# A change to a kernel

A Trainium2 kernel in Tile. Each change is traced through the code before it is run; then its result is given, and at the end why.

## The inputs

From the reference program:

~~~python
D_MODEL = 1024
BATCH = 1
SEQ = 256
DEPTH = 1
MLA_HEADS = 8
MLA_Q_RANK = 384
MLA_KV_RANK = 256
MLA_NOPE = 64
MLA_ROPE = 32
MLA_V = 64
ROPE_BASE = 10000.0
DIFF_HEADS = 4
DIFF_D = 64
IN_SPLITS = (MLA_Q_RANK, MLA_KV_RANK, MLA_ROPE,
             2 * DIFF_HEADS * DIFF_D, 2 * DIFF_HEADS * DIFF_D, DIFF_HEADS * 2 * DIFF_D)
IN_WIDTH = sum(IN_SPLITS)
IN_OFFSETS = tuple(int(v) for v in np.cumsum(IN_SPLITS)[:-1])
REL_BUCKETS = 32
REL_MAX_DIST = 128
MEM_LEN = 256
MEM_HEADS = 4
MEM_HEAD_DIM = D_MODEL // MEM_HEADS
D_FF = 2816
Q_BLOCK = 128
ALPHA = (2.0 * DEPTH) ** 0.25
BETA = (8.0 * DEPTH) ** -0.25
LN_EPS = 1e-5
RMS_EPS = 1e-6
DEPTH_2 = 2
HEAD_DIM = 64
N_HEADS = D_MODEL // HEAD_DIM
HEADS_A = (N_HEADS * 3) // 8
HEADS_B = N_HEADS // 4
HEADS_C = N_HEADS - HEADS_A - HEADS_B
D_A = HEADS_A * HEAD_DIM
D_B = HEADS_B * HEAD_DIM
D_C = HEADS_C * HEAD_DIM
D_MIX = D_A + D_B + D_C
D_PROJ = 2 * D_A + 2 * D_B + 3 * D_C
CONV_A_WIDTH = 31
CONV_C_WIDTH = 3
def setup_inputs(seed=0):
    out = dict(first_inputs(seed))
    for name, value in second_inputs(seed + 1).items():
        if name != "x":
            out[name + "_2"] = value
    for name, value in third_inputs(seed + 2).items():
        if name != "x":
            out[name + "_3"] = value
    return out
def setup_inputs(seed=0):
    import zlib
    import numpy as np
    out = dict(_drawn_inputs(seed))
    spreads = {}
    factors = {'q_norm_g': 8.0,
     'kv_norm_g': 8.0,
     'lam_q1': 3.017,
     'lam_k1': 4.56,
     'lam_q2': 2.973,
     'lam_k2': 4.108,
     'diff_norm_g': 3.338,
     'b_gate': 4.084,
     'norm1_g_3': 8.0,
     'q_norm_g_3': 8.0,
     'k_norm_g_3': 8.0,
     'conv_b_3': 8.0,
     'd_skip_3': 200.0,
     'ssd_norm_g_3': 8.0,
     'norm2_g_3': 8.0,
     'w_peer_q_3': 3.755,
     'peer_keys1_3': 3.769,
     'peer_keys2_3': 3.819,
     'peer_u_3': 4.098,
     'peer_v_3': 3.735}
    for name, (base, spread) in spreads.items():
        noise = np.random.default_rng([zlib.crc32(name.encode()), seed]).standard_normal(out[name].shape)
        drawn = base * np.exp(spread * noise) if base else spread * noise
        out[name] = __import__('jax').numpy.asarray(drawn.astype(out[name].dtype))
    for name, factor in factors.items():
        out[name] = (out[name] * factor).astype(out[name].dtype)
    return out
~~~

## The kernel

This version passes the check below. Parts that the changes do not touch are left out, as marked.

~~~python
import math
from contextlib import ExitStack
import numpy as np
import concourse.bass as bass
from concourse import mybir
F32 = mybir.dt.float32
F32R = mybir.dt.float32r
BF16 = mybir.dt.bfloat16
U32 = mybir.dt.uint32
AF = mybir.ActivationFunctionType
OP = mybir.AluOpType
AX = mybir.AxisListType
# ... lines 13 to 23 left out
        self.K, self.k, self.at = K, k, 0.0
    def __call__(self, us):
        self.at = max(self.at, self.K.now - 3000) + us * self.k
# ... lines 27 to 38 left out
    def __init__(self, hi, lo, ready=False):
# ... lines 40 to 47 left out
    def at(self, k, s=slice(None)):
        return self.p[0][:, k, s], self.p[1][:, k, s]
class LayerNorm:
    def __init__(self, K, xs, i, a, eps, T=True):
        self.K, self.xs, self.i, self.a, self.eps, self.T = K, xs, i, a, eps, T
        self.ys, self.xT = [], None
    def load(self):
        K = self.K
        self.g = K.bcast(2 * self.i, 1024, "lg", K.big, bufs=1)
        self.b = K.bcast(2 * self.i + 1, 1024, "lb", K.big, bufs=1)
    def fin(self, t, acc):
# ... lines 59 to 63 left out
        for n in range(2):
            c = slice(n * 512, n * 512 + 512)
            nc.vector.scalar_tensor_tensor(r[:, c], self.xs[t][:, c], self.a, acc[n], op0=OP.mult, op1=OP.add)
            nc.vector.bn_stats(st[:, n], r[:, c])
        mv, rs = K.ln_rs(st, 2, self.eps)
        y = K.t([128, 1024], f"x{t}", K.xp)
        for n in range(2):
            c = slice(n * 512, n * 512 + 512)
            nc.vector.scalar_tensor_tensor(y[:, c], r[:, c], mv[:, 0:1], self.g[:, c], op0=OP.subtract, op1=OP.mult)
        for n in range(2):
            c = slice(n * 512, n * 512 + 512)
            nc.vector.scalar_tensor_tensor(y[:, c], y[:, c], rs[:, :1], self.b[:, c], op0=OP.mult, op1=OP.add)
        self.ys.append(y)
        if self.T:
            K.spawn(K.tchain(y, t, self.xT), L_LN)
class Gated:
    def __init__(self, K, ya):
        self.K, self.ya, self.xT = K, ya, None
# ... lines 82 to 99 left out
class RmsNorm:
    def __init__(self, K, xs, row, half=False, final=None, last=False, spill=None):
        self.K, self.xs, self.row, self.half, self.final, self.last, self.spill = K, xs, row, half, final, last, spill
    def load(self):
        K = self.K
# ... lines 105 to 107 left out
    def fin(self, t, acc):
# ... lines 109 to 111 left out
        for n in range(2):
            c = slice(n * 512, n * 512 + 512)
            if self.half:
                K.nc.vector.scalar_tensor_tensor(x[:, c], acc[n], 0.5, x[:, c], op0=OP.mult, op1=OP.add)
            else:
                K.nc.vector.tensor_tensor(x[:, c], acc[n], x[:, c], op=OP.add)
        lat = L_RMS
        if self.final is not None:
            lat += L_RMS
            rs = K.rms_rs(x)
            for n in range(2):
                c = slice(n * 512, n * 512 + 512)
                K.nc.vector.scalar_tensor_tensor(x[:, c], x[:, c], rs, self.gf[:, c], op0=OP.mult, op1=OP.mult)
# ... lines 125 to 127 left out
class Kern:
    def __init__(self, tc, A):
        self.tc, self.nc, self.A = tc, tc.nc, A
        self.now, self.tasks = 0.0, []
        self.made, self.coming = {}, []
# ... lines 133 to 152 left out
    def spawn(self, gen, wait=None):
        self.tasks.append([self.cond(wait), gen])
# ... lines 155 to 185 left out
    def pool(self, ctx, name, bufs, **kw):
        return ctx.enter_context(self.tc.tile_pool(name=name, bufs=bufs, **kw))
    def open_base(self, ctx):
        self.const = self.pool(ctx, "const", 1)
        self.sm = self.pool(ctx, "sm", 2)
        self.xt0 = self.pool(ctx, "xt0", 1)
        self.flip = 0
        self.ps = self.pool(ctx, "ps", 8, space=PSUM)
        nc = self.nc
        self.ident = self.const.tile([128, 128], F32, name="ident")
        nc.gpsimd.memset(self.ident, 0.0)
        nc.gpsimd.affine_select(out=self.ident, in_=self.ident, compare_op=OP.not_equal, fill=1.0, base=0,
                                pattern=[[-1, 128]], channel_multiplier=1)
# ... lines 199 to 205 stand in the diff
        self.base = self.wh, self.wl
        self.rings = [self.base]
    def more_weights(self, ctx, n, share=False):
        w = self.pool(ctx, "w2h", n), self.pool(ctx, "w2l", n)
        if share:
            self.rings = [self.base, w]
            ctx.callback(setattr, self, "rings", [self.base])
        return w
# ... lines 214 to 217 left out
    def W(self, src, kg, cb, pool=None, eng=None):
        nc = self.nc
        key = src.tensor.name, src.offset
        if key in self.made:
            return self.made.pop(key)
        n = kg * cb
        if pool is None:
            pool = self.rings[0]
            self.rings = self.rings[1:] + [pool]
        wh, wl = pool
        eng = eng or self.one
        raw = self.wr.tile([128, 2048], F32, name="wraw", tag="wraw")
        nc.sync.dma_start(raw[:, :n], src)
        kk = max(1, 1024 // cb)
        parts = []
        for i, k0 in enumerate(range(0, kg, kk)):
            m = min(kk, kg - k0) * cb
            h = wh.tile([128, 1024], F32R, name="whi", tag="whi")
            l = wl.tile([128, 1024], F32R, name="wlo", tag="wlo")
            r = raw[:, k0 * cb:k0 * cb + m]
            nc.scalar.activation(h[:, :m], r, AF.Copy)
            eng[i % len(eng)].tensor_tensor(l[:, :m], r, h[:, :m].bitcast(F32), op=OP.subtract)
            parts.append((h, l))
        def get(k, c0=0, c1=cb):
            h, l = parts[k // kk]
            o = (k % kk) * cb
            return h[:, o + c0:o + c1], l[:, o + c0:o + c1]
        return get
    def ahead(self):
        for src, kg, cb in self.coming:
            self.made[src.tensor.name, src.offset] = self.W(src, kg, cb, self.base)
        self.coming = []
# ... lines 250 to 253 left out
    def hl(self, src, hi, lo, eng=None):
        self.nc.scalar.activation(hi, src, AF.Copy)
        (eng or self.nc.vector).tensor_tensor(lo, src, hi.bitcast(F32), op=OP.subtract)
    def fm256(self, xT, w, kt=8, ncol=2):
        p = self.bank([128, 2, 256])
        for b in range(ncol):
            for k in range(kt):
# ... lines 261 to 268 stand in the diff
        for k in range(kt):
            self.mm3(p[:, :cb], xT.at(k, ts(t)), ws[k // kg](k % kg), k == 0, k == kt - 1)
        return p
# ... lines 272 to 277 left out
    def rstd(self, ms, n, scale, eps, tag="rs"):
        v = self.t([128, 32], tag + "e")
        r = self.t([128, 32], tag)
        self.nc.gpsimd.tensor_scalar(v[:, :n], ms, scale, eps, op0=OP.mult, op1=OP.add)
        self.nc.gpsimd.tensor_tensor(r[:, :n], v[:, :n], self.nhalf[:, :n], op=OP.pow)
        return r
    def ln_rs(self, st, nb, eps):
        mv = self.t([128, 2], "mv")
        self.nc.vector.bn_aggr(mv, st[:, :nb])
        return mv, self.rstd(mv[:, 1:2], 1, 1.0, eps)
# ... lines 288 to 291 left out
    def new_xT(self, last=False):
        self.flip = 0 if last else 1 - self.flip
        xt = self.xt1 if self.flip else self.xt0
        return XT(xt.tile([128, 8, 256], F32R, name="xh", tag="xh"),
                  xt.tile([128, 8, 256], F32R, name="xl", tag="xl"))
    def to_T(self, h, n, t, xT, k0=0):
# ... lines 298 to 310 left out
    def rms_rs(self, x):
# ... lines 312 to 319 left out
        nc.gpsimd.tensor_scalar(v, ms[:, 0:1], ms[:, 1:2], 1e-6, op0=OP.add, op1=OP.add)
        nc.gpsimd.tensor_tensor(r, v, self.nhalf[:, :1], op=OP.pow)
        return r
    def rms_to_T(self, x, t, g, xT, lat):
        rs = self.rms_rs(x)
        h = self.t([128, 1024], "hn", self.big)
        for j in range(2):
            c = slice(j * 512, j * 512 + 512)
            self.nc.vector.scalar_tensor_tensor(h[:, c], x[:, c], rs, g[:, c], op0=OP.mult, op1=OP.mult)
        self.spawn(self.tchain(h, t, xT), lat)
# ... lines 330 to 336 stand in the diff
        NF, TM, TAIL = 11, 2, 3
        acc = [[None, None], [None, None]]
        def weights(f, pool=None, eng=None):
            return [self.W(A[n][lead + (0, f)], 8, 256, pool, eng) for n in (n1, n3)]
# ... lines 341 to 353 left out
        pools = self.base, self.w2
        ws = [weights(0, pools[0])]
        for t in range(2):
            yield xT.ev[t]
            for f in range(TM):
                if f == len(ws):
                    ws.append(weights(f, pools[f], self.two))
                p = self.bank([128, 2, 256])
                for i, w in enumerate(ws[f]):
# ... lines 363 to 365 left out
                self.spawn(turn(glu(p), t, hs[f]), L_GLU)
# ... lines 367 to 381 left out
        def down(fs):
            ws = {f: self.W(A[n2][lead + (f, 0)], 2, 1024, self.w2) for f in fs}
# ... lines 384 to 390 left out
            for t in range(2):
                for part in (fs[:-1], fs[-1:]) if last and t == 0 else (fs,):
                    for n in range(2):
                        for f in part:
                            yield hs[f].ev[t]
                            for b in range(2):
                                self.mm3(acc[t][n], hs[f].at(b, ts(t)), ws[f](b, n * 512, n * 512 + 512),
# ... lines 398 to 403 left out
        for f in range(TM, NF):
            hs.append((yield from up(f)))
# ... lines 406 to 410 left out
    def softmax(self, S, nh, nk, scale):
# ... lines 412 to 416 left out
        for h in range(nh):
            nc.scalar.activation(S[:, h, :nk], S[:, h, :nk], AF.Exp, bias=nm[:, h:h + 1], scale=scale,
# ... lines 419 to 421 left out
    def scores4(self, t, nk, pool, mm, evac, halves=False):
# ... lines 423 to 428 left out
        for sl in sets:
            hs = range(4)[sl]
            banks.append(self.bank([128, len(hs), nk]))
# ... lines 432 to 447 left out
    def block1(self):
        nc, A = self.nc, self.A
        xT = self.new_xT()
# ... lines 451 to 456 left out
            yield
        self.spawn(late(), 20000)
        n = LayerNorm(self, xs, 0, 2.0 * ALPHA, 4e-5)
# ... lines 460 to 482 stand in the diff
        raw = self.wr.tile([128, 2048], F32, name="wraw", tag="wraw")
        self.nc.sync.dma_start(raw, src)
        r = raw.rearrange("p (k c) -> p k c", k=8)
# ... lines 486 to 490 left out
    def mixer1(self, xT, prep):
        nc, A = self.nc, self.A
        mm = nc.tensor.matmul
        with ExitStack() as ctx:
# ... lines 495 to 501 stand in the diff
            gd = self.bcast(9, 128, "gd", m1)
            nc.vector.tensor_scalar(gd, gd, 0.8, None, op0=OP.mult)
            bg = m1.tile([128, 16], F32, name="bg")
# ... lines 505 to 520 left out
                self.to_T(cn, 5, t, cT)
                self.done(cT.ev[t], L_HL)
            ws = []
            for t in range(2):
# ... lines 525 to 531 stand in the diff
                        self.mm3(p, xT.at(k, ts(t)), ws[j][k // 3](k % 3), k == 0, k == 7)
# ... lines 533 to 540 stand in the diff
                dst = (qd if c < 2 else kd)[:, 2 * (c % 2):2 * (c % 2) + 2]
                nc.scalar.activation(dst, p, AF.Copy)
            vd = [m1.tile([128, 512], F32, name=f"vd{t}") for t in range(2)]
            ws = self.tm_w("w_in_v", 0)
            for t in range(2):
                p = self.tm_t(xT, ws, t)
                nc.scalar.activation(vd[t], p, AF.Copy)
                yield
            qT = m1.tile([96, 8, 256], F32, name="qT")
            kT = m1.tile([96, 8, 256], F32, name="kT")
            vm = [m1.tile([128, 8, 64], F32, name=f"vm{t}") for t in range(2)]
            qt = [self.t([128, 8, 96], f"qt{t}", a1) for t in range(2)]
            kt = [self.t([128, 8, 96], f"kt{t}", a1) for t in range(2)]
# ... lines 554 to 571 left out
            for t in range(2):
                kr = ca[t][:, None, 640:672]
                a, b = rope(kr, t, 1)
                nc.vector.tensor_tensor(kt[t][:, :, 64:], a.to_broadcast([128, 8, 32]), b.to_broadcast([128, 8, 32]),
                                        op=OP.add)
            yield cT.ev
            for j in range(2):
                w = self.W(A["w_q_b"][0, j], 3, 384)
                for t in range(2):
# ... lines 581 to 586 left out
                    if j == 1:
                        a, b = rope(qt[t][:, :, 64:], t, 8)
                        nc.vector.tensor_tensor(qt[t][:, :, 64:], a, b, op=OP.add)
                        self.spawn(turn(qt[t], qT, t), 3000)
            for j in range(2):
                w = self.W(A["w_kv_b"][0, j], 2, 512)
                for t in range(2):
# ... lines 594 to 597 left out
                    nc.scalar.activation(kt[t][:, 4 * j:4 * j + 4, :64], p[:, :, :64], AF.Copy)
                    nc.scalar.activation(vm[t][:, 4 * j:4 * j + 4], p[:, :, 64:], AF.Copy)
                    yield
                    if j == 1:
                        self.spawn(turn(kt[t], kT, t), 1500)
            yield lambda: left.n == 4
            pA.close()
            b1 = self.pool(ctx, "b1", 1)
            self.sp = self.pool(ctx, "sp", 3)
            mask = b1.tile([128, 256], F32, name="mask")
# ... lines 608 to 614 stand in the diff
            nlam = prep["nlam"]
            S3, pv1 = Sem(3), Sem(1)
            oT = XT(b1.tile([128, 4, 256], F32R, name="oTh"), b1.tile([128, 4, 256], F32R, name="oTl"))
            sc = 96 ** -0.5
            def latent_attn(g):
                P = []
                for t in range(2):
# ... lines 622 to 625 left out
                    def evac(S, p, sl, hs):
                        nc.vector.scalar_tensor_tensor(S[:, sl, :nk], p, sc,
                                                       mk[:, None, :].to_broadcast([128, len(hs), nk]),
                                                       op0=OP.mult, op1=OP.add)
# ... lines 630 to 634 left out
                    P.append(S)
# ... lines 636 to 641 left out
            odT = XT(b1.tile([128, 4, 256], F32R, name="odTh"), b1.tile([128, 4, 256], F32R, name="odTl"))
            ods = {}
            def diff_attn(t, g):
                nk = 128 * (t + 1)
                def score(p, h):
                    b = slice(64 * (h % 2), 64 * (h % 2) + 64)
                    j = 2 * g + h // 2
                    self.mm(p, qd[b, j, ts(t)], kd[b, j, :nk], True, True)
                def evac(S, p, sl, hs):
                    nc.vector.scalar_tensor_tensor(S[:, sl, :nk], p, 0.125,
                                                   bias[:, 4 * g:4 * g + 4, 256 - nk:][:, sl], op0=OP.mult, op1=OP.add)
# ... lines 653 to 655 left out
                for i in range(2):
# ... lines 657 to 659 left out
                    nc.vector.scalar_tensor_tensor(S[:, 2 * i, :nk], S[:, 2 * i, :nk], rc[:, 2 * i:2 * i + 1],
                                                   S[:, 2 * i + 1, :nk], op0=OP.mult, op1=OP.add)
# ... lines 662 to 666 left out
                for i in range(2):
# ... lines 668 to 672 left out
                    qs.append(q)
# ... lines 674 to 682 left out
                o = self.t([128, 4, 128], "od", b1)
# ... lines 684 to 688 left out
                rs = self.rstd(ms, 4, 1.0 / 128, 1e-6)
                for hd in range(4):
                    nc.vector.scalar_tensor_tensor(o[:, hd], o[:, hd], rs[:, hd:hd + 1], gd, op0=OP.mult, op1=OP.mult)
# ... lines 692 to 694 left out
            for t in range(2):
                for g in range(2):
                    self.spawn(diff_attn(t, g))
            for g in range(2):
                self.spawn(latent_attn(g))
            gate = b1.tile([128, 8, 256], F32, name="gate")
            g2 = [self.t([128, 1024], "hn", self.big).rearrange("p (j c) -> p j c", j=4) for _ in range(2)]
            gates = [gate[:, j] for j in range(8)] + [g[:, j] for g in g2 for j in range(4)]
            for c in range(8):
                w = self.W(A["w_gate"][0, c], 8, 256)
                p = yield from self.fm256(xT, w)
                for b in range(2):
                    j = 2 * c + b
                    nc.scalar.activation(gates[j], p[:, b], AF.Tanh, bias=bg[:, j:j + 1], scale=0.5)
                    nc.vector.tensor_scalar(gates[j], gates[j], 0.5, 0.5, op0=OP.mult, op1=OP.add)
            mixT = self.new_xT()
            for cb in range(2):
                wd = self.W(A["w_up_diff"][0, cb], 4, 512)
                wm = self.W(A["w_up_mla"][0, cb], 4, 512)
                ps = [self.bank([128, 2, 256]) for _ in range(4)]
                for i, w, src in ((1, wd, odT), (0, wm, oT)):
                    yield src.ev
                    for f in range(4):
                        for k in range(4):
                            self.mm3(ps[f][:, i], w(k, f * 128, f * 128 + 128), src.at(k), k == 0, k == 3)
                        if i == 0:
                            j = 4 * cb + f
                            a = self.t([128, 2, 256], "ga", b1, bufs=1)
                            nc.vector.tensor_tensor(a[:, 0], gates[j], ps[f][:, 0], op=OP.mult)
                            nc.vector.tensor_tensor(a[:, 1], gates[8 + j], ps[f][:, 1], op=OP.mult)
                            nc.vector.tensor_tensor(a[:, 0], a[:, 0], a[:, 1], op=OP.add)
# ... lines 726 to 730 left out
    def causal_out(self, P, v, oT, j, Ssem, lock):
# ... lines 732 to 736 left out
        for h in range(4):
            if h > 1:
                pv(h - 2)
            q.append(self.causal_pT(P[0][:, h], P[1][:, h], self.sp))
# ... lines 741 to 749 left out
    def out_proj(self, xT, name, nxt, n=6):
        with ExitStack() as ctx:
            w2 = self.more_weights(ctx, n)
            yield from self.out_proj_(xT, name, nxt, [self.base] + [w2 if n > 2 * i else self.base for i in range(3)])
    def out_proj_(self, xT, name, nxt, pools):
        nxt.load()
        acc = [[self.bank([128, 512]) for _ in range(2)] for _ in range(2)]
        for grp in ([0], [1], [2, 3]):
            ws = [self.W(self.A[name][kp, 0], 2, 1024, pools[kp]) for kp in grp]
            if grp[-1] == 3:
                self.ahead()
            for t in range(2):
                yield xT.ev[t]
                for n in range(2):
                    for kp, w in zip(grp, ws):
# ... lines 765 to 773 left out
    def prepare(self, prep):
# ... lines 775 to 781 left out
        nc.vector.tensor_reduce(s[:, :2], pr, axis=AX.X, op=OP.add)
        nc.scalar.activation(s[:, 2:4], s[:, 0:2], AF.Exp)
        r = self.t([128, 1], "nlam", self.const)
        nc.vector.tensor_tensor(r, s[:, 3:4], s[:, 2:3], op=OP.subtract)
        nc.vector.tensor_scalar(r, r, -(0.8 - 0.6 * math.exp(0.0)), None, op0=OP.add)
# ... lines 787 to 808 left out
    def mem_attn(self, xT, mp):
        nc, A = self.nc, self.A
# ... lines 811 to 814 left out
        for name, src, dst in (("mem_w_k", mT, kT), ("mem_w_q", xT, qT)):
            for c in range(4):
                w = self.W(A[name][0, c], 8, 256)
                yield src.ev
                p = yield from self.fm256(src, w)
# ... lines 820 to 836 left out
        for t in range(2):
            self.spawn(attn(t), 1500)
        for j in range(2):
            ws = self.tm_w("mem_w_v", j)
            for t in range(2):
                p = self.tm_t(mT, ws, t)
# ... lines 843 to 854 left out
        for h in range(4):
# ... lines 856 to 861 left out
            qs.append(q)
# ... lines 863 to 865 left out
        for e in oT.ev:
            self.done(e, L_HL)
        return oT
# ... lines 869 to 884 stand in the diff
    def mixer2(self, xT, l, nxt):
        nc, A = self.nc, self.A
        c0 = 16 + l * 111
        col = lambda i, j=None: self.cols[:, c0 + i:c0 + (i + 1 if j is None else j)]
# ... lines 889 to 895 stand in the diff
            nc.sync.dma_start(ws, A["w_sT_2"][l])
            nc.gpsimd.affine_select(out=ws, in_=ws, compare_op=OP.is_ge, fill=0.0, base=0,
                                    pattern=[[0, 4], [1, 128]], channel_multiplier=-1)
            bs = m.tile([128, 4], F32, name="bs")
            nc.sync.dma_start(bs, A["b_sT_2"][l])
            gb = self.bcast(19 + l, 512, "gb", m)
            def spatial(t, pb):
                u = self.t([128, 512], "bu", m2)
# ... lines 904 to 912 stand in the diff
                    self.mm(p[:, h], ws[:, h], v[:, h * 64:h * 64 + 64], True, True)
                o = self.t([128, 256], "bo", m2)
                for h in range(4):
                    c = slice(h * 64, h * 64 + 64)
                    nc.vector.scalar_tensor_tensor(o[:, c], p[:, h], bs[:, h:h + 1], u[:, c], op0=OP.add, op1=OP.mult)
# ... lines 918 to 932 stand in the diff
                    src = av[:, j, k:k + 256]
                    if k == 0:
                        nc.vector.tensor_scalar(cv[:, j], src, wk, col(93 + j), op0=OP.mult, op1=OP.add)
                    else:
                        nc.vector.scalar_tensor_tensor(cv[:, j], src, wk, cv[:, j], op0=OP.mult, op1=OP.add)
# ... lines 938 to 940 left out
            def norm_a(t):
# ... lines 942 to 945 left out
                mv, rs = self.ln_stats(pf, 384, 1e-5)
                y = self.t([128, 384], "ay", m2)
                nc.vector.tensor_scalar(y, pf, mv[:, 0:1], rs[:, :1], op0=OP.subtract, op1=OP.mult)
# ... lines 949 to 952 left out
                y = self.t([128, 384], "ay", m2).rearrange("p (j c) -> p j c", j=3)
                for j in range(3):
                    nc.scalar.activation(y[:, j], p[:, j], AF.Silu, scale=col(96 + j), bias=col(99 + j))
# ... lines 956 to 964 stand in the diff
                nc.scalar.activation(hv, p[:, 0], AF.Copy, scale=0.5)
                nc.vector.scalar_tensor_tensor(av[:, j, 30:], th, 1.0, hv, op0=OP.add, op1=OP.mult)
                self.spawn(taps(j))
            for t in range(2):
                self.spawn(norm_a(t), lambda: left.n == 3)
            self.spawn(spatial(1, self.tm_t(xT, wb, 1)))
# ... lines 971 to 973 left out
            for j in range(3):
                w = self.W(A["w_in_cx_2"][l, 0, j], 8, 256, eng=ge)
                p = yield from self.fm256(xT, w)
# ... lines 977 to 979 left out
            for j0, n in ((0, 2), (2, 1)):
                w = self.W(A[f"w_in_cb{n}_2"][l, 0, 0], 8, 128 * n, eng=ge)
                p = yield from self.fm256(xT, w, ncol=n)
                for i in range(n):
# ... lines 984 to 986 left out
                    for k in (1, 2):
                        nc.vector.scalar_tensor_tensor(x, cc[:, j, k:k + 256], col(102 + 3 * j + k), x,
                                                       op0=OP.mult, op1=OP.add)
# ... lines 990 to 995 left out
            for grp, pool in (((3, 4), self.base), ((5, 6), self.base), ((7, 0, 1, 2), wx)):
                ws = [self.W(A["w_out_2"][l, k, 0], 1, 1024, pool, ge) for k in grp]
                if pool is wx:
                    self.ahead()
                for t in range(2):
                    for n in range(2):
                        for k, w in zip(grp, ws):
# ... lines 1003 to 1009 left out
    def block3(self, xs, xT):
        nc, A = self.nc, self.A
        xd = self.tc.dram_tile([256, 1024], F32, name="xres")
        with ExitStack() as ctx:
# ... lines 1014 to 1023 left out
            for t in range(2):
                for n in range(2):
                    c = slice(n * 512, n * 512 + 512)
                    nc.vector.tensor_tensor(mixed[t][:, c], mixed[t][:, c], acc[t][n], op=OP.mult)
                    nc.vector.tensor_tensor(mixed[t][:, c], mixed[t][:, c], ya[t][:, c], op=OP.add)
                self.spawn(self.tchain(mixed[t], t, mixT), 2500)
# ... lines 1030 to 1032 left out
    def gates3(self, name, xT, dst):
        nc = self.nc
        for n in range(2):
            c = slice(n * 512, n * 512 + 512)
            ws = self.tm_w(name, n)
            for t in range(2):
                p = self.tm_t(xT, ws, t)
                nc.scalar.activation(dst[t][:, c], p, AF.Tanh, scale=0.5)
                nc.vector.tensor_scalar(dst[t][:, c], dst[t][:, c], 0.5, 0.5, op0=OP.mult, op1=OP.add)
                yield
    def moba(self, xT, ctx, p3, ya):
# ... lines 1044 to 1050 stand in the diff
                       allow_small_or_imprecise_dtypes=True)
        nc.gpsimd.affine_select(out=dist, in_=dist, compare_op=OP.is_ge, fill=-NEG, base=128,
                                pattern=[[-1, 256]], channel_multiplier=1)
        oT = self.new_xT()
        def qk(p, t, dst, gc, ev):
# ... lines 1056 to 1060 left out
            nc.vector.tensor_reduce(ms, sq, axis=AX.X, op=OP.add)
            rs = self.rstd(ms, 8, 1.0 / 64, 1e-6)
            nc.vector.tensor_tensor(x, x, rs[:, :8, None].to_broadcast([128, 8, 64]), op=OP.mult)
# ... lines 1064 to 1070 left out
        def attn(hf, g, qT, kT, v):
            P = []
            for t in range(2):
# ... lines 1074 to 1078 left out
                def evac(S, p, sl, hs):
                    for i, h in enumerate(hs):
                        slope = 2.0 ** (-8.0 * (8 * hf + 4 * g + h + 1) / 16)
                        nc.vector.scalar_tensor_tensor(S[:, h, :nk], dist[:, 256 - nk:], -8.0 * slope,
                                                       p[:, i], op0=OP.mult, op1=OP.add)
# ... lines 1084 to 1088 left out
                P.append(S)
            yield L_SM
            yield from self.causal_out(P, lambda h: (v[0][:, 4 * g + h], v[1][:, 4 * g + h]), oT, 4 * hf + 2 * g, S3, pv1)
            left.put()
# ... lines 1093 to 1099 stand in the diff
                    yield from X3.take()
                    p = self.tm_t(xT, ws[i], t)
                    self.spawn(qk(p, t, dst[i], self.c3 + 192 + i, evs[2 * t + i]))
                    yield
            if hf == 0:
                dt = yield from self.ssd_dt(xT, p3, S3)
            v = [self.t([128, 8, 64], f"v{t}", a2) for t in range(2)]
            ws = self.tm_w("w_in_v_3", hf)
            for t in range(2):
                p = self.tm_t(xT, ws, t)
                nc.scalar.activation(v[t].rearrange("p h d -> p (h d)"), p, AF.Copy)
                yield
            for g in range(2):
                self.spawn(attn(hf, g, *dst, v), evs)
# ... lines 1114 to 1118 left out
    def ssd_dt(self, xT, p3, S3):
        nc, A = self.nc, self.A
# ... lines 1121 to 1125 left out
        w = self.W(A["w_in_dt_3"][0, 0], 8, 32)
# ... lines 1127 to 1129 left out
        def rest():
# ... lines 1131 to 1133 left out
            nc.scalar.activation(x, p[:32], AF.Identity, bias=sc[:, 0:1])
# ... lines 1135 to 1138 left out
            nc.vector.tensor_scalar(u, e, 1.0, None, op0=OP.add)
            nc.vector.tensor_scalar(d, u, -1.0, None, op0=OP.add)
            nc.vector.tensor_scalar(z, d, 0.0, None, op0=OP.is_equal)
            nc.vector.tensor_tensor(d, d, z, op=OP.add)
# ... lines 1143 to 1147 left out
            nc.vector.tensor_tensor(r, r, z, op=OP.add)
            nc.vector.scalar_tensor_tensor(r, x, 0.0, r, op0=OP.max, op1=OP.add)
            nc.vector.tensor_scalar(d, r, ea, -1.0, op0=OP.mult, op1=OP.mult)
            nc.vector.memset(e, 1.0)
            nc.vector.tensor_tensor_scan(u, e, d, 0.0, op0=OP.mult, op1=OP.add)
# ... lines 1153 to 1161 left out
        self.spawn(rest())
        yield
        return dtT, nac, acd
    def ssd(self, xT, ctx, dt, mixed):
        nc, A = self.nc, self.A
        dtT, nac, acd = dt
        s1 = self.pool(ctx, "s1", 1)
# ... lines 1169 to 1175 stand in the diff
        tri = s1.tile([128, 3, 128], F32, name="tri")
        nc.gpsimd.memset(tri, 1.0)
        for i in (0, 2):
            nc.gpsimd.affine_select(out=tri[:, i], in_=tri[:, i], compare_op=OP.is_ge, fill=0.0, base=0,
# ... lines 1180 to 1184 left out
        def conv(p, j, dst):
            nc.scalar.activation(dst, p, AF.Identity, scale=ch[:, 4 * j + 3:4 * j + 4], bias=ch[:, 128 + j:129 + j])
            for k in (2, 1, 0):
                s = 3 - k
                nc.vector.scalar_tensor_tensor(dst[:, s:], p[:, :256 - s], ch[:, 4 * j + k:4 * j + k + 1], dst[:, s:],
                                               op0=OP.mult, op1=OP.add)
        def silu2(x):
            th = self.t([128, 2, 256], "th2", s1)
            nc.scalar.activation(th, x, AF.Tanh)
            nc.vector.scalar_tensor_tensor(x, th, 1.0, x, op0=OP.add, op1=OP.mult)
        def rest(g, bc, xs, z):
# ... lines 1196 to 1200 left out
            for r in range(4):
                h = 4 * g + r
                m = self.t([128, 3, 128], "m", s4)
                nc.vector.tensor_scalar(m[:, 0:2], ab[:, r].rearrange("p (a b) -> p a b", a=2), nac[:, 0, h:h + 1], 0.0,
                                        op0=OP.add, op1=OP.min)
                nc.vector.tensor_scalar(m[:, 2], ab[:, r, 128:], nac[:, 1, h:h + 1], 0.0, op0=OP.add, op1=OP.min)
                nc.scalar.activation(m, m, AF.Exp)
                ms.append(m)
# ... lines 1209 to 1212 left out
            cb = self.t([128, 3, 128], "cb", s2)
            nc.vector.tensor_tensor(cb, p, tri, op=OP.mult)
            for m in ms:
                nc.gpsimd.tensor_tensor(m, m, cb, op=OP.mult)
# ... lines 1217 to 1232 left out
            for i in range(2):
                d = c3 + 176 + 2 * g + i
                nc.vector.scalar_tensor_tensor(yy[:, i], xs[:, i], self.cols[:, d:d + 1], y[:, i],
                                               op0=OP.mult, op1=OP.add)
            nc.vector.tensor_tensor(yy, yy, z, op=OP.mult)
# ... lines 1238 to 1244 stand in the diff
                for i in range(2):
                    self.mm(p[:, t], sq[:, i, ts(t)], ones, i == 0, i == 1)
            mean = self.t([128, 2], "msy")
            nc.vector.tensor_copy(mean, p[:, 0:2, 0])
            rs = self.rstd(mean, 2, 1.0 / 256, 1e-6, "ry")
            dg = self.t([128, 2, 128], "dg", s2)
            for t in range(2):
                nc.vector.tensor_scalar(dg[:, t], self.ident, rs[:, t:t + 1], None, op0=OP.mult)
# ... lines 1253 to 1273 left out
        for g in range(8):
# ... lines 1275 to 1278 left out
            w = self.W(A["w_in_bc_3"][0, g], 8, 256)
            p = yield from self.fm256(xT, w)
# ... lines 1281 to 1283 left out
            w = self.W(A["w_in_xs_3"][0, g], 8, 256)
            p = yield from self.fm256(xT, w)
# ... lines 1286 to 1288 left out
            w = self.W(A["w_in_z_3"][0, g], 8, 256)
            p = yield from self.fm256(xT, w)
            nc.scalar.activation(z, p, AF.Copy, scale=0.5)
            silu2(z)
            self.spawn(rest(g, bc, xs, z))
# ... lines 1294 to 1296 left out
    def peer(self, xT, xd, out):
        nc, A = self.nc, self.A
        with ExitStack() as ctx:
            self.open_weights(ctx, 2, 3, 3)
# ... lines 1301 to 1305 left out
            nc.gpsimd.iota(io, pattern=[[1, 128]], base=0, channel_multiplier=0, allow_small_or_imprecise_dtypes=True)
            oh = self.pool(ctx, "oh", 2)
            actA = pk.tile([128, 64, 256], F32, name="actA")
            def u_pair(c, dst, eng=None):
                w = self.W(A["peer_uT"][0, c], 8, 256, eng=eng)
# ... lines 1311 to 1318 left out
            with ExitStack() as c2:
                tk = self.pool(c2, "tk", 1)
                self.more_weights(c2, 3, True)
# ... lines 1322 to 1370 left out
            for e in range(128):
                if e % 2 == 0:
                    w = self.W(A["peer_v"][e // 2, 0], 2, 1024)
# ... lines 1374 to 1393 left out
            for t in range(2):
                for n in range(2):
                    c = slice(n * 512, n * 512 + 512)
                    nc.vector.tensor_tensor(x[:, t, c], x[:, t, c], acc[t][n], op=OP.add)
                    nc.sync.dma_start(out[ts(t), c], x[:, t, c])
    def scores_peer(self, xT, tk, i1T, i2T, gws, left):
        nc, A = self.nc, self.A
# ... lines 1401 to 1491 left out
def build(tc, A, out, upto=4):
    K = Kern(tc, A)
# ... lines 1494 to 1514 left out
def pack(W, kg, cb):
    K, N = W.shape
# ... lines 1517 to 1521 left out
    A = {}
# ... lines 1523 to 1600 left out
        A[n] = pack(i[n][0], 2, 1024)
# ... lines 1602 to 1615 left out
    A = {k: nc.dram_tensor("in_" + k, v.shape, mybir.dt.from_np(v.dtype), kind="ExternalInput").ap()
         for k, v in arrays.items()}
# ... lines 1618 to 1622 left out
~~~

## The check

Each version is built for the chip and then run in the instruction-level simulator with its race detector on. The run must end, and the outputs must be finite and agree with the reference within bounds. A version can fail by a data race, a semaphore race, a deadlock, NaN or inf, wrong values, a read of memory that it has not written, or a refusal by the build. The simulator fills memory that was never written with NaN and refuses most reads of bytes that still belong to an earlier tile. Tile gives a tile its slot at its first write; tiles of one tag take their slots in the order in which the code first writes them, while other ready work may be reordered; a deadlock over slots is found when the kernel is built. The race detector takes semaphore waits and drains, with what follows from them, as order. Queue order serves between TensorE's matmuls and transposes, except in the row-tile case below; on another engine it does not order a compute instruction's write after an earlier compute instruction's read, whatever the distance. It also counts as data races, when nothing orders them, two engines on one PSUM bank and 32-partition quadrant, reads included; two matmuls from different row tiles of one tiling mode into one bank and quadrant; and two Pool instructions in which different Q7 cores both read or both write the same 16 partitions, the cores being counted from each operand's start partition. A wait on an engine's compute instruction covers its earlier compute instructions. Most reads of SBUF or PSUM bytes last written under another tensor's name are refused, padding included.

## Change 1, to the kernel above

~~~diff
--- before.py
+++ after.py
@@ -199,7 +199,7 @@
         self.c3 = 238
         self.nhalf = self.const.tile([128, 32], F32, name="nhalf")
         nc.vector.memset(self.nhalf, -0.5)
-    def open_weights(self, ctx, raw=3, hi=4, lo=4):
+    def open_weights(self, ctx, raw=3, hi=6, lo=6):
         self.wr = self.pool(ctx, "wr", raw)
         self.wh = self.pool(ctx, "wh", hi)
         self.wl = self.pool(ctx, "wl", lo)
@@ -261,8 +261,8 @@
                 self.mm3(p[:, b], w(k, b * 128, b * 128 + 128), xT.at(k), k == 0, k == kt - 1)
             yield
         return p
-    def tm_w(self, name, nb, kt=8, kg=4, cb=512, lead=(), pool=None):
-        return [self.W(self.A[name][lead + (g, nb)], kg, cb, pool) for g in range(kt // kg)]
+    def tm_w(self, name, nb, kt=8, kg=4, cb=512, lead=(), pools=(None, None)):
+        return [self.W(self.A[name][lead + (g, nb)], kg, cb, pools[g]) for g in range(kt // kg)]
     def tm_t(self, xT, ws, t, kt=8, cb=512):
         p = self.bank([128, 512])
         kg = kt // len(ws)
@@ -330,7 +330,7 @@
     def ffn(self, xT, n1, n3, n2, nxt, lead=()):
         with ExitStack() as ctx:
             self.hp = self.pool(ctx, "hp", 4)
-            self.w2 = self.more_weights(ctx, 8)
+            self.w2 = self.more_weights(ctx, 6)
             yield from self.ffn_(xT, n1, n3, n2, nxt, lead)
     def ffn_(self, xT, n1, n3, n2, nxt, lead):
         nc, A = self.nc, self.A
@@ -460,23 +460,23 @@
         prep = {}
         self.spawn(self.prepare(prep), 60000)
         wa = A["w_in_a"]
-        self.coming = [(wa[0, 0][:, k * 336:k * 336 + m * 336], m, 336) for k, m in ((0, 3), (3, 3), (6, 2))]
+        self.coming = [(wa[0, j][:, k * 336:k * 336 + m * 336], m, 336) for j in range(2) for k, m in ((0, 3), (3, 3), (6, 2))]
         yield from self.ffn(xT, "ffn1_w1", "ffn1_w3", "ffn1_w2", n)
         n, n0 = LayerNorm(self, n.ys, 1, ALPHA, 1e-5), n
         mixT = yield from self.mixer1(n0.xT, prep)
-        self.coming = [(A["mem_w_k"][0, c], 8, 256) for c in range(2)]
+        self.coming = [(A["mem_w_k"][0, c], 8, 256) for c in range(3)]
         yield from self.out_proj(mixT, "w_o", n)
         with ExitStack() as ctx:
             mp = self.pool(ctx, "memp", 1)
             self.sp = self.pool(ctx, "sp", 2)
-            self.more_weights(ctx, 4, True)
+            self.more_weights(ctx, 2, True)
             n, n0 = LayerNorm(self, n.ys, 2, ALPHA, 1e-5), n
             oT = yield from self.mem_attn(n0.xT, mp)
-        self.coming = [(A[k][0, 0], 8, 256) for k in ("ffn2_w1", "ffn2_w3")]
+        self.coming = [(A[k][0, f], 8, 256) for k, f in (("ffn2_w1", 0), ("ffn2_w3", 0), ("ffn2_w1", 1))]
         yield from self.out_proj(oT, "mem_w_o", n)
         n0 = n
         n = LayerNormRms(self, n0.ys, 3, 2.0 * ALPHA, 4e-5, 10)
-        self.coming = [(A[k][0, 0, 0], 8, 256) for k in ("ffn1_w_gate_2", "ffn1_w_up_2")]
+        self.coming = [(A[k][0, 0, f], 8, 256) for k, f in (("ffn1_w_gate_2", 0), ("ffn1_w_up_2", 0), ("ffn1_w_gate_2", 1))]
         yield from self.ffn(n0.xT, "ffn2_w1", "ffn2_w3", "ffn2_w2", n)
         return n.ys, n.xT
     def load_T(self, src, xT):
@@ -495,7 +495,6 @@
             m1 = self.pool(ctx, "m1", 1)
             pA = ExitStack()
             a1 = self.pool(pA, "a1", 1)
-            wx = self.more_weights(pA, 3, True)
             rot = a1.tile([128, 2, 2, 32], F32, name="rot")
             nc.sync.dma_start(rot, A["rope"])
             gq = self.bcast(8, 640, "gq", a1)
@@ -525,7 +524,7 @@
                 yield xT.ev[t]
                 for j in range(2):
                     if t == 0:
-                        ws.append([self.W(A["w_in_a"][0, j][:, k * 336:(k + m) * 336], m, 336, self.base if 3 * j + k < 4 else wx)
+                        ws.append([self.W(A["w_in_a"][0, j][:, k * 336:(k + m) * 336], m, 336, self.base)
                                    for k, m in ((0, 3), (3, 3), (6, 2))])
                     p = self.bank([128, 512])[:, :336]
                     for k in range(8):
@@ -533,8 +532,9 @@
                     nc.scalar.activation(ca[t][:, j * 336:(j + 1) * 336], p, AF.Copy)
                     yield
                 self.spawn(latent(t))
-            qd = m1.tile([128, 4, 256], F32, name="qd")
-            kd = m1.tile([128, 4, 256], F32, name="kd")
+            other = self.xt0 if self.flip else self.xt1
+            qkd = other.tile([128, 8, 256], F32, name="qkd", tag="xl")
+            qd, kd = qkd[:, 0:4], qkd[:, 4:8]
             for c in range(4):
                 w = self.W(A["w_in_qk"][0, c], 8, 256)
                 p = yield from self.fm256(xT, w)
@@ -608,7 +608,7 @@
             nc.gpsimd.memset(mask, 0.0)
             nc.gpsimd.affine_select(out=mask, in_=mask, compare_op=OP.is_ge, fill=NEG, base=128,
                                     pattern=[[-1, 256]], channel_multiplier=1)
-            bias = b1.tile([128, 8, 256], F32, name="bias")
+            bias = other.tile([128, 8, 256], F32, name="bias", tag="xh")
             rows = prep["rows"]
             nc.sync.dma_start(bias, bass.AP(tensor=rows.tensor, offset=rows.offset + 127,
                                             ap=[[510, 128], [128 * 511, 8], [1, 256]]))
@@ -869,16 +869,16 @@
     def block2(self, xs, xT):
         for l in range(2):
             n = RmsNorm(self, xs, 11 + 4 * l, True)
-            self.coming = [(self.A["w_in_b_2"][l, g, 0], 4, 512) for g in range(2)]
+            self.coming = [(self.A["w_in_b_2"][l, g, 0], 4, 512) for g in range(2)] + [(self.A["w_in_a_2"][l, 0, 0], 8, 256)]
             yield from self.ffn(xT, "ffn1_w_gate_2", "ffn1_w_up_2", "ffn1_w_down_2", n, (l,))
             n, n0 = RmsNorm(self, xs, 12 + 4 * l), n
-            self.coming = [(self.A[k][l, 0, 0], 8, 256) for k in ("ffn2_w_gate_2", "ffn2_w_up_2")]
+            self.coming = [(self.A[k][l, 0, f], 8, 256) for k, f in (("ffn2_w_gate_2", 0), ("ffn2_w_up_2", 0), ("ffn2_w_gate_2", 1))]
             yield from self.mixer2(n0.xT, l, n)
             n, n0 = RmsNorm(self, xs, 14, True) if l == 0 else RmsNorm(self, xs, 21, True, 18), n
             if l == 0:
-                self.coming = [(self.A[k][1, 0, 0], 8, 256) for k in ("ffn1_w_gate_2", "ffn1_w_up_2")]
+                self.coming = [(self.A[k][1, 0, f], 8, 256) for k, f in (("ffn1_w_gate_2", 0), ("ffn1_w_up_2", 0), ("ffn1_w_gate_2", 1))]
             else:
-                self.coming = [(self.A["w_in_q_3"][g, 0], 4, 512) for g in range(2)]
+                self.coming = [(self.A[k][g, 0], 4, 512) for k, g in (("w_in_q_3", 0), ("w_in_q_3", 1), ("w_in_k_3", 0))]
             yield from self.ffn(n0.xT, "ffn2_w_gate_2", "ffn2_w_up_2", "ffn2_w_down_2", n, (l,))
             xT = n.xT
         return xs, xT
@@ -889,7 +889,7 @@
         with ExitStack() as ctx:
             m = self.pool(ctx, "mx", 1)
             m2 = self.pool(ctx, "mx2", 2)
-            wx = self.more_weights(ctx, 6, True)
+            wx = self.more_weights(ctx, 4, True)
             mixT = self.new_xT()
             eb, ec, ea = ([Event(), Event()] for _ in range(3))
             ws = m.tile([128, 4, 128], F32, name="ws")
@@ -904,9 +904,8 @@
                 nc.scalar.activation(u, pb, AF.Gelu_apprx_tanh)
                 v = u[:, 256:]
                 mv, rs = self.ln_stats(v, 256, 1e-5)
-                nc.vector.tensor_scalar(v, v, mv[:, 0:1], rs[:, :1], op0=OP.subtract, op1=OP.mult)
-                nc.vector.tensor_tensor(v, v, gb[:, :256], op=OP.mult)
-                nc.vector.tensor_tensor(v, v, gb[:, 256:], op=OP.add)
+                nc.vector.scalar_tensor_tensor(v, v, mv[:, 0:1], gb[:, :256], op0=OP.subtract, op1=OP.mult)
+                nc.vector.scalar_tensor_tensor(v, v, rs[:, :1], gb[:, 256:], op0=OP.mult, op1=OP.add)
                 yield 6000
                 p = self.bank([128, 4, 64])
                 for h in range(4):
@@ -918,15 +917,16 @@
                 yield 2500
                 self.to_T(o, 2, t, mixT, 3)
                 self.done(eb[t], L_HL)
-            wb = self.tm_w("w_in_b_2", 0, lead=(l,))
+            ge = (nc.gpsimd,)
+            wb = self.tm_w("w_in_b_2", 0, lead=(l,), pools=(self.base, self.base))
+            wa = [self.W(A["w_in_a_2"][l, 0, j], 8, 256, wx if j else self.base, ge) for j in range(3)]
             yield xT.ev[0]
-            self.spawn(spatial(0, self.tm_t(xT, wb, 0)))
+            self.spawn(spatial(0, self.tm_t(xT, wb, 0)), 12000)
             yield
             av = m.tile([128, 3, 30 + 256], F32, name="av")
             nc.gpsimd.memset(av[:, :, :30], 0.0)
             cv = m.tile([128, 3, 256], F32, name="cv")
             left = Sem(0)
-            ge = (nc.gpsimd,)
             def taps(j):
                 for k in range(31):
                     wk = col(31 * j + k)
@@ -956,9 +956,8 @@
                 self.hl(y, mixT[0][:, 0:3, ts(t)], mixT[1][:, 0:3, ts(t)])
                 self.done(ea[t], 3000)
             for j in range(3):
-                w = self.W(A["w_in_a_2"][l, 0, j], 8, 256, wx)
                 yield xT.ev
-                p = yield from self.fm256(xT, w)
+                p = yield from self.fm256(xT, wa[j])
                 th = self.t([128, 256], "th", m2)
                 hv = self.t([128, 256], "hv", m2)
                 nc.scalar.activation(th, p[:, 1], AF.Tanh, scale=0.5)
@@ -1044,7 +1043,7 @@
         nc, A = self.nc, self.A
         a1 = self.pool(ctx, "ma", 1)
         a2 = self.pool(ctx, "mb", 2)
-        wx = self.more_weights(ctx, 4, True)
+        wx = self.more_weights(ctx, 2, True)
         S3, X3, pv1, left = Sem(3), Sem(3), Sem(1), Sem(0)
         dist = a1.tile([128, 256], F32, name="dist")
         nc.gpsimd.iota(dist, pattern=[[-1, 256]], base=128, channel_multiplier=1,
@@ -1093,7 +1092,8 @@
         for hf in range(2):
             dst = [self.t([128, 4, 256], n + "T", a2) for n in "qk"]
             evs = [Event() for _ in range(4)]
-            ws = [self.tm_w("w_in_q_3", hf, pool=self.base), self.tm_w("w_in_k_3", hf, pool=wx)]
+            ws = [self.tm_w("w_in_q_3", hf, pools=(self.base, self.base)),
+                  self.tm_w("w_in_k_3", hf, pools=(self.base, wx))]
             for t in range(2):
                 yield xT.ev[t]
                 for i in range(2):
@@ -1169,7 +1169,6 @@
         s2 = self.pool(ctx, "s2", 2)
         s3 = self.pool(ctx, "s3", 3)
         s4 = self.pool(ctx, "s4", 4)
-        wo = self.more_weights(ctx, 2)
         c3 = self.c3
         ch = s1.tile([128, 160], F32, name="ch")
         nc.vector.tensor_scalar(ch, self.cols[:, c3:c3 + 160], 0.5, None, op0=OP.mult)
@@ -1238,7 +1237,7 @@
             sq = self.t([128, 2, 256], "ysq", s2)
             nc.scalar.activation(sq, yy, AF.Square)
             yield from oroom.take()
-            w = self.W(A["w_ssd_o_3"][g, 0], 2, 1024, wo)
+            w = self.W(A["w_ssd_o_3"][g, 0], 2, 1024)
             yield 3000
             p = self.bank([128, 4, 128])
             for t in range(2):
~~~

### Trace

1. Hunks in order.
 - `open_weights`: base pools `wh`/`wl` go from 4+4 to 6+6 slots of [128,1024] fp32 (4 KiB each).
 - `tm_w`: `pool` becomes `pools[g]`.
 - `ffn`: `w2` goes from 8 to 6.
 - `block1`: `coming` lists grow; the `mem_attn` share pool goes from 4 to 2.
 - `mixer1`: share pool `wx` (3) removed; all `w_in_a` goes to base; `qd`/`kd` become halves of `qkd`, tag "xl" of the other xT pool; `bias` becomes tag "xh" there.
 - `block2`: three preloads each.
 - `mixer2`: `wx` from 6 to 4, two fused vector ops replace three, `wa` loaded early, `spatial(0)` delayed by 12000.
 - `moba`: `wx` from 4 to 2, the K weights split over base and `wx`.
 - `ssd`: `wo` removed, its weight goes through the ring.

2. Unit of slots. A `W` with n = 2048 makes two tiles in `wh` and two in `wl`: for 8x256, kk = 4 gives two; for 4x512, kk = 2 gives two; for 2x1024, kk = 1 gives two. For cb = 336, kk = 3, so each of the m = 3, 3, 2 pieces makes one tile.

3. Can `ahead()` for `w_in_a` overfill base? Two j times three pieces is 6 tiles in 6 slots. Keys: `k * 336` starts match the `(k + m) * 336` slices in `mixer1`, as only name and offset form the key. In `mixer1` all six are popped at t = 0 and read last at t = 1, before `w_in_qk` asks for base. `ws.append` comes only at t == 0, so nothing is fetched twice. Afterwards `w_q_b` (3x384, kk = 2) takes 2 tiles, `w_kv_b` 1, `tm_w("w_in_v")` 4, and `wd` with `wm` 4, all within 6. Whether `prepare` calls `W` lies in left-out lines.

4. `out_proj` with n = 6: kp0 takes 2 base tiles, kp1 2 of `w2`, kp2 and kp3 4 of `w2`. `ahead()` runs in the last group, after the kp0 matmuls are written, and needs 6 base tiles. Those slots free without help from later code.

5. `mem_attn`: c = 0, 1, 2 of `mem_w_k` are popped without rotating the ring. c = 3 goes to base, then q goes w, base, w, base, then v goes w, base, w, base. Each visit to the 2-slot pool is one `W` of 2 tiles, and the preceding user there has been read. It fits.

6. `ffn` with `w2` = 6. With preloads, f = 0 pops 4 base tiles, f = 1 pops `w1` from base and puts `w3` in `w2` (2). Without preloads f = 1 takes 4 of `w2`. Does `down(fs)` exceed it? Each f takes 2, so TAIL = 3 takes 6, exactly full. The grouping of the earlier calls is in left-out lines; a group of four would need 8. The printed constant `TAIL` gives three. In the last group base is wanted for 6 preloads; the `up` weights there have been read.

7. Keys for `block2`: `weights` reads `A[n][lead + (0, f)]`, which equals `[l, 0, f]`; `tm_w` reads `lead + (g, nb)`, which equals `[l, g, 0]`. `w_in_q_3` `[g, 0]` and `w_in_k_3` `[0, 0]` match hf = 0. All are popped.

8. `qkd` lifetime. Who owns the other pool's "xl"? `block1` calls `new_xT` first, and the first layer norm makes the next, so `xT` in `mixer1` sits in the current flip and the other holds the ffn input, whose readers are all written before. `qkd` is 8*256*4 = 8 KiB, equal to the slot. c = 0..3 writes chunks 0-1, 2-3, 4-5, 6-7, so every byte is written before a score reads it. `qd[b, j, ts(t)]` takes partitions through dim 0. Where `cT` is allocated is left out; nothing printed puts it in the xT pools.

9. `bias` in "xh": its DMA has no dependence on xT data. Does `mixT = self.new_xT()` take the slot too soon? The flip selects this same pool, and its slot is taken at first write. The combination that fills `mixT` follows `yield src.ev` for `odT` and `oT`; `odT` is finished by `diff_attn`, the reader of `qkd` and `bias`. The waits on the new writes therefore point to instructions written earlier, and no cycle forms.

10. `mixer2` slots. `wb` 4 + `wa[0]` 2 = 6 base; `wa[1]`, `wa[2]` = 4 in `wx` of 4. `spatial(1, self.tm_t(xT, wb, 1))` reads `wb` last before the `cx` weights. Out groups: (3, 4) 2 base, (5, 6) 2 base, (7, 0, 1, 2) 4 in `wx`, at one tile each; then `ahead` 6 base. Fits. `ge` is defined before its first use now. The GpSimd subtractions touch SBUF only.

11. Delay of `spatial(0)`: it holds one PSUM bank longer. Each `fm256` bank in the j loop is consumed right after, so 8 banks are far from spent. The later `eb` events still gate the output matmuls by data.

12. Fused ops: `(v - mean) * g`, then `v * rs + b`. Up to rounding this equals the old result. `mv[:, 0:1]` and `rs[:, :1]` are [P,1] fp32 scalars, and `gb` is SBUF. The Trainium skill's page on VectorE says a same-engine read after write needs a semaphore; Tile adds it from the tile accesses. Both tensors start at partition 0.

13. `moba`: base q 4 + k g0 2 = 6; k g1 2 in `wx` of 2. Then `ssd_dt` takes 1 base tile, v takes `wx` 2 and base 2. hf = 1 repeats after all are read.

14. `ssd`: can the shared base stall? `rest(g)` holds 2 after `oroom.take()`, while the main loop holds 2 at a time (`W`, then `fm256`). With one holder that is 4; with two it is 6. The count of `oroom` is left out, but the old two-slot pool held just one such weight. `gates3` wants 4 beside it: 6. This closes if `oroom` is one.

15. Space, in 4 KiB tiles of both halves. `ffn`: 8+16 = 24 becomes 12+12 = 24. `mem_attn`: 16, 16. `mixer2`: 20, 20. `moba`: 16, 16. `ssd`: 12, 12. `mixer1` after `pA`: base +16 KiB, `qd`/`kd` -8, `bias` -8, so zero; before it, smaller. `out_proj`: +16 KiB, to 24 tiles, equal to `ffn`, which also has `hp`; in `block1` that closes it. A call within `block3`'s pools would lie in left-out lines.

16. Weighing: no printed line gives a fault. The riskiest new access is `bias`/`qkd` in the xT slots before `mixT`; `yield src.ev` closes it. Remaining doubt rests on hidden group sizes, `oroom`, and a `block3` space total. The forecast is that the version passes.

Verdict before the run: it passes the check (chance of passing: 82 in 100).

### Result

The version passed the check.

## Why change 1 passed

A near version deadlocked:

~~~text
DeadlockException: Deadlock detected!
Tile whi_17154 (needed by I-17156, InstActivation from kernel.py::238) is waiting for a slot of tag 'whi' (without tag= or offset=, a tile's tag is its name) of pool 'w2h' (bufs=2); all of that tag's slots are held by whi_17144, whi_17148.
Tile wraw_17565 (needed by I-17566, InstDMACopy from kernel.py::230) is waiting for a slot of tag 'wraw' (without tag= or offset=, a tile's tag is its name) of pool 'wr' (bufs=3); all of that tag's slots are held by wraw_17152, wraw_17464, wraw_17555.
If the tiles on a line above must be live at the same time, raise bufs= for their tag or give some of them another tag.
[cut]
~~~

From that version to this one:

~~~diff
--- before.py
+++ after.py
@@ -262,6 +262,6 @@
             yield
         return p
-    def tm_w(self, name, nb, kt=8, kg=4, cb=512, lead=(), pool=None):
-        return [self.W(self.A[name][lead + (g, nb)], kg, cb, pool) for g in range(kt // kg)]
+    def tm_w(self, name, nb, kt=8, kg=4, cb=512, lead=(), pools=(None, None)):
+        return [self.W(self.A[name][lead + (g, nb)], kg, cb, pools[g]) for g in range(kt // kg)]
     def tm_t(self, xT, ws, t, kt=8, cb=512):
         p = self.bank([128, 512])
@@ -919,5 +919,5 @@
                 self.done(eb[t], L_HL)
             ge = (nc.gpsimd,)
-            wb = self.tm_w("w_in_b_2", 0, lead=(l,), pool=self.base)
+            wb = self.tm_w("w_in_b_2", 0, lead=(l,), pools=(self.base, self.base))
             wa = [self.W(A["w_in_a_2"][l, 0, j], 8, 256, wx if j else self.base, ge) for j in range(3)]
             yield xT.ev[0]
@@ -1093,5 +1093,6 @@
             dst = [self.t([128, 4, 256], n + "T", a2) for n in "qk"]
             evs = [Event() for _ in range(4)]
-            ws = [self.tm_w("w_in_q_3", hf, pool=self.base), self.tm_w("w_in_k_3", hf, pool=wx)]
+            ws = [self.tm_w("w_in_q_3", hf, pools=(self.base, self.base)),
+                  self.tm_w("w_in_k_3", hf, pools=(self.base, wx))]
             for t in range(2):
                 yield xT.ev[t]
~~~

The tightest place is `moba` at `hf == 1`. The share pool is now `self.more_weights(ctx, 2, True)`, so `wx` has two hi and two lo slots. A 4x512 weight has `kk = 2` and makes two tiles in each, so K's two groups need four. `tm_t` reads both groups for t = 0 and again for t = 1, so the group 0 tiles are held until their t = 1 reads, and in this kernel those reads come behind t = 0 matmuls that need group 1.

The passing line `pools=(self.base, wx)` puts group 0 in base (Q 4 + K 2 = 6 of 6) and group 1 in `wx` (2 of 2).

The near version kept `pool=wx` for both groups. At `hf == 0`, K group 0 is already in base through `coming`, so `wx` gets two tiles and fits. At `hf == 1` nothing is preloaded, and four are wanted in two slots. The message matches: `whi_17154` waits on `w2h` (bufs=2), held by `whi_17144` and `whi_17148`, likely the group 0 tiles. The full `wraw` pool is likely a consequence, with `wraw_17152` likely the raw tile of that stalled weight. The half is inferred from the code, since the message prints no `hf`. The slot counts come from the code, the stall from the message. The build stopped there, so no program existed to run.

On a chip. No chip run of this version is shown, and a pass in the simulator leaves that open.

The trace in hindsight. Step 13 decided it: "base q 4 + k g0 2 = 6; k g1 2 in `wx` of 2", with hf = 1 counted the same way. It did not note that only hf = 0 has K group 0 preloaded, which is why hf = 1 is the tight half. Step 6 (size of the `down` groups), step 8 (where `cT` lives), step 14 (the count of `oroom`) and step 15 (the `block3` total) rested on left-out lines or a guess. The pass shows that slots and space suffice at build and that the `qkd` and `bias` reuse raised no error in the simulator; it does not reveal the hidden values.

To carry over. When a weight pool shrinks and preloads are added, count the tiles that must be live together per pool on a trip without preloads too, here `hf == 1`, not only on the first trip where `made` hides part of the demand.
